# A change to a kernel

A Trainium2 kernel in raw Bass. Each change is traced through the code before it is run; then its result is given, and at the end why.

## The inputs

From the reference program:

~~~python
D_MODEL = 2048
BATCH = 1
SEQ = 256
DEPTH = 1
DEC_BATCH = 1
DEC_SEQ = 512
PAST_LEN = 128
MLA_HEADS = 8
Q_LORA = 512
KV_LORA = 256
QK_NOPE = 128
QK_ROPE = 64
QK_HEAD = QK_NOPE + QK_ROPE
V_HEAD = 128
MLA_WIDTH = MLA_HEADS * V_HEAD
ROPE_THETA = 10000.0
Q_BLOCK = 128
GDN_HEADS = 8
GDN_DK = 128
GDN_DV = 128
GDN_WIDTH = GDN_HEADS * GDN_DV
QKV_GDN = 2 * GDN_HEADS * GDN_DK + GDN_HEADS * GDN_DV
CONV_W = 5
CHUNK = 64
MIX_WIDTH = MLA_WIDTH + GDN_WIDTH
SPLITS = (Q_LORA, KV_LORA, QK_ROPE, QKV_GDN, GDN_WIDTH, GDN_HEADS, GDN_HEADS, GDN_HEADS, GDN_HEADS)
IN_COLS = Q_LORA + KV_LORA + QK_ROPE + QKV_GDN + GDN_WIDTH + 4 * GDN_HEADS
N_EXPERTS = 16
EXPERT_FF = 1024
CAPACITY_FACTOR = 2
EPS = 1e-6
kernel_name = "hybrid_mla_gdn_ec_encoder"
_drawn_inputs = setup_inputs
def setup_inputs(seed: int = 0) -> dict:
    key = jax.random.key(seed)
    ks = jax.random.split(key, 24)
    f32 = jnp.float32
    def nrm(k, shape, scale):
        return jax.random.normal(k, shape, f32) * scale
    def gain(k, n):
        return 1.0 + 0.02 * jax.random.normal(k, (DEPTH, n), f32)
    dt = jnp.exp(jax.random.uniform(ks[12], (2, DEPTH, GDN_HEADS), f32, math.log(1e-3), math.log(1e-1)))
    dt_bias = dt + jnp.log(-jnp.expm1(-dt))
    a_log = jnp.log(jax.random.uniform(ks[13], (2, DEPTH, GDN_HEADS), f32, 1.0, 16.0))
    return {
        "x_prompt": jax.random.normal(ks[0], (BATCH, SEQ, D_MODEL), f32),
        "x_sample": jax.random.normal(ks[1], (DEC_BATCH, DEC_SEQ, D_MODEL), f32),
        "norm1_g": gain(ks[2], D_MODEL),
        "w_in": nrm(ks[3], (DEPTH, D_MODEL, IN_COLS), D_MODEL ** -0.5),
        "q_a_norm_g": gain(ks[4], Q_LORA),
        "w_q_b": nrm(ks[5], (DEPTH, Q_LORA, MLA_HEADS * QK_HEAD), Q_LORA ** -0.5),
        "kv_a_norm_g": gain(ks[6], KV_LORA),
        "w_kv_b": nrm(ks[7], (DEPTH, KV_LORA, MLA_HEADS * (QK_NOPE + V_HEAD)), KV_LORA ** -0.5),
        "q_norm_g": gain(ks[8], QK_HEAD),
        "k_norm_g": gain(ks[9], QK_HEAD),
        "conv_w": nrm(ks[10], (DEPTH, CONV_W, QKV_GDN), CONV_W ** -0.5),
        "a_log_fwd": a_log[0],
        "a_log_bwd": a_log[1],
        "dt_bias_fwd": dt_bias[0],
        "dt_bias_bwd": dt_bias[1],
        "gdn_norm_g": gain(ks[11], GDN_DV),
        "w_o": nrm(ks[14], (DEPTH, MIX_WIDTH, D_MODEL), MIX_WIDTH ** -0.5),
        "norm2_g": gain(ks[15], D_MODEL),
        "w_router": nrm(ks[16], (DEPTH, D_MODEL, N_EXPERTS), D_MODEL ** -0.5),
        "w_gate": nrm(ks[17], (DEPTH, N_EXPERTS, D_MODEL, EXPERT_FF), D_MODEL ** -0.5),
        "w_up": nrm(ks[18], (DEPTH, N_EXPERTS, D_MODEL, EXPERT_FF), D_MODEL ** -0.5),
        "w_down": nrm(ks[19], (DEPTH, N_EXPERTS, EXPERT_FF, D_MODEL), EXPERT_FF ** -0.5),
    }
def setup_inputs(seed=0):
    import zlib
    import numpy as np
    out = dict(_drawn_inputs(seed))
    spreads = {}
    factors = {'norm1_g': 3.309,
     'q_a_norm_g': 8.0,
     'kv_a_norm_g': 8.0,
     'q_norm_g': 8.0,
     'k_norm_g': 8.0,
     'gdn_norm_g': 4.25,
     'norm2_g': 3.691}
    for name, (base, spread) in spreads.items():
        noise = np.random.default_rng([zlib.crc32(name.encode()), seed]).standard_normal(out[name].shape)
        drawn = base * np.exp(spread * noise) if base else spread * noise
        out[name] = __import__('jax').numpy.asarray(drawn.astype(out[name].dtype))
    for name, factor in factors.items():
        out[name] = (out[name] * factor).astype(out[name].dtype)
    return out
~~~

## The kernel

This version passes the check below. Parts that the changes do not touch are left out, as marked.

~~~python
import math
from contextlib import ExitStack
import numpy as np
import concourse.bass as bass
from concourse import mybir
F32 = mybir.dt.float32
U32 = mybir.dt.uint32
ALU = mybir.AluOpType
ACT = mybir.ActivationFunctionType
AX = mybir.AxisListType.X
P = 128
D = 2048
SP_, SS_ = 256, 512
T = SP_ + SS_
NT = T // P
TILES_P = SP_ // P
KD = D // P
QL, KVL, ROPE, NOPE, VH = 512, 256, 64, 128, 128
QH = NOPE + ROPE
HALF = ROPE // 2
# ... lines 21 to 26 left out
NE, FF = 16, 1024
CP, CS = 2 * SP_ // NE, 2 * SS_ // NE
CT = CP + CS
# ... lines 30 to 39 left out
N_PART = 6
# ... lines 41 to 83 left out
class Kernel:
    def __init__(self, nc, a, ctx):
        self.nc, self.a, self.ctx = nc, a, ctx
        self.psum = ctx.enter_context(nc.psum_tensor("psum", [P, 8, 512], F32))
        sb = self.sb
# ... lines 89 to 99 left out
    def sb(self, name, shape, dt=F32, ctx=None):
        return (ctx or self.ctx).enter_context(self.nc.sbuf_tensor(name, shape, dt))
    def sem(self, name, ctx=None):
        return (ctx or self.ctx).enter_context(self.nc.semaphore(name))
# ... lines 104 to 114 left out
    def __init__(self, eng, sem, base=0):
        self.eng, self.sem, self.base, self.n = eng, sem, base, 0
# ... lines 117 to 122 left out
def latents(k):
    nc, a, ps = k.nc, k.a, k.psum
# ... lines 125 to 127 left out
    k.ring = [flat[u // 3][:, 4096 * (u % 3):4096 * (u % 3) + 4096] for u in range(6)]
# ... lines 129 to 131 left out
    k.part = nc.dram_tensor("output_part", [N_PART, P, 512], F32).ap()
    k.wt = nc.dram_tensor("weight_sums", [4, 2, P, H * 512], F32).ap()
    k.slot = [k.wbuf[:, v // 2, H * (v % 2):H * (v % 2) + H, :] for v in range(4)]
    k.s_ring = [k.sem(f"unit_loaded{q}") for q in range(6)]
    k.ring_base = [16 * COMBOS] * 2 + [8 * COMBOS] * 2 + [0] * 2
# ... lines 137 to 140 left out
    sb = lambda n, s: k.sb(n, s, ctx=L)
# ... lines 142 to 145 left out
    k.rows = nc.dram_tensor("gate_rows", [2, NT, H, 2, P], F32).ap()
# ... lines 147 to 165 left out
    with ExitStack() as c:
        sb = lambda n, s: k.sb(n, s, ctx=c)
        sem = lambda n: k.sem(n, c)
# ... lines 169 to 197 left out
        s_first = sem("transpose_constants_loaded")
# ... lines 199 to 203 left out
        s_acc = sem("projection_done")
# ... lines 205 to 212 left out
        s_ga = sem("gate_scalar")
# ... lines 214 to 219 left out
        with block_ctx as block:
            @block.sync
            def _(sp):
# ... lines 223 to 226 left out
                def load_w(g):
                    if g >= 2:
                        sp.wait_ge(s_acc, NT * (g - 1))
# ... lines 230 to 238 left out
                def comb_load(u):
                    q, j, half = u // 4, (u // 2) % 2, u % 2
# ... lines 241 to 246 left out
                def comb_store(lo, hi):
                    for u in range(lo, hi):
                        q, j, half = u // 4, (u // 2) % 2, u % 2
# ... lines 250 to 255 left out
                sp.dma_start(k.square[:], a["square"][:, 0:5 * P]).then_inc(s_first, 16)
                sp.dma_start(n1g[:], a["norm1_g"].rearrange("o (p k) -> p (o k)", k=KD)).then_inc(s_first, 16)
# ... lines 258 to 292 left out
                sp.wait_ge(s_acc, 2 * NT + Z_AT[7, 2] + 1)
# ... lines 294 to 304 left out
            def _(act):
# ... lines 306 to 322 left out
                def latent(u, n):
                    acc = ps[:, u % 3, :]
                    act.wait_ge(s_acc, u + 1)
# ... lines 326 to 338 left out
                    nc.scalar.copy(abr[:, :, :, t], acc[:, NKV:NKV + 32].rearrange("p (k x) -> p k x", k=2)).then_inc(s_lat, 1)
# ... lines 340 to 349 left out
                nc.scalar.activation(gt[:, 1, :], gt[:, 1, :], ACT.Exp, scale=-1.0).then_inc(s_ga, 1)
                nc.scalar.activation(gt[:, 3, :], abr[:, 1].rearrange("p x t -> p (x t)"), ACT.Exp, scale=-1.0).then_inc(s_ga, 1)
                act.wait_ge(s_const, NCONST)
                nc.scalar.activation(alog[:], alog[:], ACT.Exp).then_inc(s_ga, 1)
                act.wait_ge(s_ga, 1)
                nc.scalar.activation(gt[:, 1, :], gt[:, 1, :], ACT.Ln, bias=1.0).then_inc(s_ga, 1)
# ... lines 356 to 363 left out
            def _(dve):
                st = Steps(dve, s_vec)
                st.done(nc.vector.memset(eps_sb[:], EPS))
                dve.wait_ge(s_first, 32)
# ... lines 368 to 387 left out
                def product(p, i):
                    n = Z_AT[p, i]
                    dve.wait_ge(s_acc, 2 * NT + n + 1)
# ... lines 391 to 422 left out
                dve.wait_ge(s_ga, 4)
# ... lines 424 to 491 left out
            def _(pool):
                st = Steps(pool, s_comb)
                for u in range(COMBOS):
                    w = comb[:, u % 2]
                    pool.wait_ge(s_cl[u % 2], 32 * (u // 2 + 1))
                    odd = w.rearrange("p (g h) c -> p g h c", h=2)[:, :, 1]
                    st.done(nc.gpsimd.tensor_tensor(w[:, 0:2], odd, w[:, 0:2], ALU.subtract))
                    st.settle()
                    st.done(nc.gpsimd.tensor_tensor(w[:, 3], w[:, 3], w[:, 0], ALU.subtract))
                    st.settle()
                    st.done(nc.gpsimd.tensor_tensor(w[:, 2], w[:, 2], w[:, 3], ALU.subtract))
            @block.tensor
            def _(pe):
                pe.wait_ge(s_first, 32)
# ... lines 506 to 514 left out
                def project(u, lo=0, hi=KD):
# ... lines 516 to 529 left out
                    if hi == KD:
                        last.then_inc(s_acc, 1)
# ... lines 532 to 553 left out
                def z_product(p, i):
                    n = Z_AT[p, i]
                    tokens = {1: a11, 2: a12, 3: zsum, 4: a22, 5: zsum, 6: zsum, 7: zsum}[p][i]
# ... lines 557 to 574 left out
                    for d in range(HK):
                        last = nc.tensor.matmul(ps[:, n % 3, :], tokens[:, d, :], weights[:, d, :], start=(d == 0), stop=(d == HK - 1))
                    last.then_inc(s_acc, 1)
# ... lines 578 to 594 left out
                    for i in range(3):
                        z_product(p, i)
                pe.wait_ge(s_gv, 7)
                pe.wait_ge(k.s_wa, 32)
# ... lines 599 to 604 stand in the diff
        last = nc.tensor.matmul(ps[:, 5, 0:2 * QH], k.qlT[:, kk, t * P:(t + 1) * P], k.wq[:, kk, :],
                                start=(kk == 0), stop=(kk == 3))
    last.then_inc(s_pq, 1)
    if wait_kv:
        wait_kv()
    for kk in range(2):
        last = nc.tensor.matmul(ps[:, 6, :], k.kvlT[:, kk, t * P:(t + 1) * P], k.wkv[:, kk, :],
                                start=(kk == 0), stop=(kk == 1))
    last.then_inc(s_pkv, 1)
def attention(k):
    nc, a, ps = k.nc, k.a, k.psum
    units = [(h, s, t) for h in range(2) for s in range(2) for t in range(*SEGS[s])]
    NU = len(units)
    N = HP * NU
    BATCHES = ([("q", h, b) for h in range(2) for b in range(2)] + [("k", h, b) for h in range(2) for b in range(2)]
               + [("kr", 0, b) for b in range(2)] + [("qr", 0, b) for b in range(2)])
    NB = len(BATCHES)
    BY_ACT, BY_DVE = (0, 1, 2, 3, 8, 9), (4, 5, 6, 7, 10, 11)
    last_unit = lambda g: max(u for u in range(NU) if 2 * units[u][0] + units[u][1] == g)
    GROUP_END = {last_unit(g): g for g in range(4)}
    with ExitStack() as c:
        sb = lambda n, s: k.sb(n, s, ctx=c)
        sem = lambda n: k.sem(n, c)
        wq, wkv = k.wq, k.wkv
        spare = k.wbuf[:, 1].rearrange("p k n -> p (k n)")
        pT = spare[:, 0:8 * SS_].rearrange("p (b j q) -> p b j q", b=2, j=4)
        qT = spare[:, 8 * SS_:8 * SS_ + 4 * T].rearrange("p (b h t) -> p b h t", b=2, h=2)
        kg = sb("kg", [P, NT, ROPE])
        gain = sb("gain", [P, 2, QH])
        slot = k.wg[:, 1].rearrange("p k n -> p (k n)")
# ... lines 635 to 666 left out
        s_ta = sem("mla_stored_scalar")
# ... lines 668 to 688 left out
        with nc.Block() as block:
            @block.sync
            def _(sp):
                sp.dma_start(gain[:, 0, :], a["q_norm_g"][0].partition_broadcast(P)).then_inc(s_c, 16)
                sp.dma_start(gain[:, 1, :], a["k_norm_g"][0].partition_broadcast(P)).then_inc(s_c, 16)
                sp.dma_start(gcol[:, 0:1], a["q_norm_g"][0, 0:NOPE].rearrange("(p o) -> p o", o=1)).then_inc(s_c, 16)
                sp.dma_start(gcol[:, 1:2], a["k_norm_g"][0, 0:NOPE].rearrange("(p o) -> p o", o=1)).then_inc(s_c, 16)
                def load_w(i):
                    sp.wait_ge(s_pq, i * NT)
                    sp.dma_start(wq[:], wq_d[:, :, i * 2 * QH:(i + 1) * 2 * QH]).then_inc(s_w, 16)
                    sp.wait_ge(s_pkv, i * NT)
                    sp.dma_start(wkv[:], wkv_d[:, :, i * 2 * (NOPE + VH):(i + 1) * 2 * (NOPE + VH)]).then_inc(s_w, 16)
                load_w(1)
                for m in range(3):
                    sp.wait_ge(s_zg, 3 + m + 1)
                    sp.dma_start(k.zs[Z_PAIRS[m][1], :, 0:512], pr[:, m, :]).then_inc(s_out, 16)
                for i in range(HP):
                    if i + 2 < HP:
                        load_w(i + 2)
                    sp.wait_ge(s_mix, 4 * (i + 1))
                    sp.dma_start(k.mix[2 * i:2 * i + 2].rearrange("h p t -> p h t"), mix_sb[:]).then_inc(s_out, 16)
                sp.wait_ge(s_out, HP * 16 + 48)
            @block.tensor
            def _(pe):
                def project(i, t):
                    n = i * NT + t
                    if t == 0:
                        pe.wait_ge(s_w, 32 * (i + 1))
                        if i:
                            pe.wait_ge(s_ta, 6 * i)
# ... lines 719 to 722 left out
                def transposes(i, b):
                    kind, h, half = BATCHES[b]
# ... lines 725 to 730 left out
                    elif i == 0 and b >= 4:
                        pe.wait_ge(s_ta, b - 3)
                    elif i and b < 6:
                        pe.wait_ge(s_ta, 6 * i + b - 1)
                    elif i and b < 10:
                        pe.wait_ge(s_tv, 6 * i + b - 5)
                    elif i:
                        pe.wait_ge(s_ta, 6 * i + b - 5)
# ... lines 739 to 749 left out
                def scores(n):
# ... lines 751 to 753 left out
                    if n % NU == 0:
                        pe.wait_ge(s_ta, 6 * (i + 1))
# ... lines 756 to 787 left out
                def first_qkv(lo, hi):
                    for step in range(lo, min(hi, 2 * KD)):
                        d = step % KD
                        if step == 0:
                            pe.wait_ge(k.s_wg[0], 16)
                            pe.wait_ge(s_ta, 6 * HP)
# ... lines 794 to 838 left out
            def _(dve):
# ... lines 840 to 860 left out
                def store(i, b):
                    kind, h, half = BATCHES[b]
                    dve.wait_ge(s_tp, i * NB + b + 1)
                    cols = slice(3 * half * P, 3 * half * P + 3 * P)
                    if kind == "qr":
                        nc.vector.tensor_copy(qrT[:, i % 2, cols], ps[:, turn_bank(i, b), 0:3 * P]).then_inc(s_tv, 1)
                    else:
                        nc.vector.tensor_scalar(kT[:, i % 2, h, cols], ps[:, turn_bank(i, b), 0:3 * P], gcol[:, 1:2], None, ALU.mult).then_inc(s_tv, 1)
# ... lines 869 to 942 left out
            def _(pool):
                pool.wait_ge(s_c, 64)
                st = Steps(pool, s_pool)
                for i in range(HP):
                    pool.wait_ge(s_sq, i * NT + NT)
                    qr = qraw[:, :, :, NOPE:]
                    st.done(nc.gpsimd.tensor_tensor(qr, qr, bcast(bcast(gain[:, 0, NOPE:], 1, 2), 1, NT), ALU.mult))
                    st.settle()
                    lo, hi = qr[..., 0:HALF], qr[..., HALF:]
                    st.done(nc.gpsimd.tensor_tensor(tmp[:, 0], lo, cos2, ALU.mult))
                    st.done(nc.gpsimd.tensor_tensor(tmp[:, 1], hi, sin2, ALU.mult))
                    st.settle()
                    if i:
                        pool.wait_ge(s_tp, NB * i)
                    st.done(nc.gpsimd.tensor_tensor(qrot[..., 0:HALF], tmp[:, 0], tmp[:, 1], ALU.subtract))
                    st.settle()
                    st.done(nc.gpsimd.tensor_tensor(tmp[:, 0], hi, cos2, ALU.mult))
                    st.done(nc.gpsimd.tensor_tensor(tmp[:, 1], lo, sin2, ALU.mult))
                    st.settle()
                    nc.gpsimd.tensor_tensor(qrot[..., HALF:], tmp[:, 0], tmp[:, 1], ALU.add).then_inc(s_qr, 1)
                    pool.wait_ge(s_qr, i + 1)
            @block.scalar
            def _(act):
# ... lines 966 to 998 left out
                def store(i, b):
                    kind, h, half = BATCHES[b]
                    act.wait_ge(s_tp, i * NB + b + 1)
                    cols = slice(3 * half * P, 3 * half * P + 3 * P)
                    if kind == "q":
                        nc.scalar.activation(qT[:, i % 2, h, cols], ps[:, turn_bank(i, b), 0:3 * P], ACT.Copy, scale=gcol[:, 0:1]).then_inc(s_ta, 1)
                    else:
                        if i:
                            act.wait_ge(s_sc, NU * i)
                        nc.scalar.copy(krT[0:ROPE, 0, cols], ps[0:ROPE, turn_bank(i, b), 0:3 * P])
                        nc.scalar.copy(krT[ROPE:P, 1, cols], ps[ROPE:P, turn_bank(i, b), 0:3 * P]).then_inc(s_ta, 1)
# ... lines 1010 to 1017 left out
                def store_probs(n):
# ... lines 1019 to 1024 left out
                    nc.scalar.copy(pT[:, g % 2, 0:w, q0:q0 + P], ps[:, 2 + n % 2, 0:w * P].rearrange("p (j q) -> p j q", q=P)).then_inc(s_ptc, 1)
# ... lines 1026 to 1073 left out
def deltanet(k):
    nc, a, ps = k.nc, k.a, k.psum
# ... lines 1076 to 1080 left out
    with ExitStack() as c:
        sb = lambda n, s: k.sb(n, s, ctx=c)
        sem = lambda n: k.sem(n, c)
# ... lines 1084 to 1167 left out
        part = [(pre, y)[o // 3][:].rearrange("p b n -> p (b n)")[:, 512 * (o % 3):512 * (o % 3) + 512] for o in range(N_PART)]
# ... lines 1169 to 1179 left out
        with nc.Block() as block:
            @block.sync
            def _(sp):
# ... lines 1183 to 1236 left out
            def _(pe):
# ... lines 1238 to 1288 left out
                def gram(i, r):
# ... lines 1290 to 1298 left out
                    for x in range(2):
                        tiles = group_tiles(2 * r + x)
                        for d in range(2):
                            cols = slice(tiles[d] * P, tiles[d] * P + P)
# ... lines 1303 to 1361 left out
                def output(i):
                    pe.wait_ge(s_on, i + 1)
                    pe.wait_ge(s_oc, (i + 1) * NG)
                    for b in range(4):
                        h, half = b // 2, b % 2
# ... lines 1367 to 1395 left out
                def round_(i, r):
                    c, more = 2 + r, i + 1 < HP
                    a, b = IN_LEVEL[r]
                    for lv in range(1, LV + 1):
                        at = (a + b) * (lv - 1)
# ... lines 1401 to 1456 left out
            def _(act):
                st = Steps(act, s_act)
                act.wait_ge(s_vec, 3)
                def copy_tile(i, c):
# ... lines 1461 to 1467 left out
                    nc.scalar.copy(pre[:, c % 2, 2 + SP_ + 4:2 + SP_ + 4 + SS_], ps[:, b, 0:SS_]).then_inc(s_copied, 1)
                    act.wait_ge(s_proj, n + 1)
                    nc.scalar.copy(pre[:, c % 2, 2:2 + SP_], ps[:, b + 1, 0:SP_]).then_inc(s_pre, 1)
                def silu(i, c):
# ... lines 1472 to 1482 left out
                    nc.scalar.activation(dst[:, SP_:T], y[:, c % 2, SP_ + 4:SP_ + 4 + SS_], ACT.Silu).then_inc(s_silu, 1)
# ... lines 1484 to 1499 left out
                def store_kv(i, b):
# ... lines 1501 to 1503 left out
                    nc.scalar.copy(dst[:, t:t + 2].rearrange("p t h c -> p (t h c)"), ps[:, bank, :]).then_inc(s_kvc, 1)
# ... lines 1505 to 1511 left out
                def vectors(i, g):
# ... lines 1513 to 1524 left out
                    row = rows[:, x, :, 0]
                    nc.scalar.activation(row, row, ACT.Exp).then_inc(s_eg, 1)
                def store_inverse(i, r, x):
                    act.wait_ge(s_tr[x], i * 3 + r + 1)
                    nc.scalar.copy(tinv[:, x].rearrange("p n c -> p (n c)"), ps[:, x, :]).then_inc(s_t[x], 1)
                def scan(i, g, part):
                    x, tiles = g % 2, group_tiles(g)
                    z = 4 + 2 * x
                    if part == 1:
                        act.wait_ge(s_vn, i * NG + g + 1)
                        nc.scalar.copy(vn[:].rearrange("p n c -> p (n c)"), ps[:, z + 1, :]).then_inc(s_vc, 1)
# ... lines 1536 to 1545 left out
                def store_output(i):
                    for b in range(4):
                        h, half = b // 2, b % 2
                        act.wait_ge(s_ot, i * 4 + b + 1)
                        dst = mix_sb[:, h] if i + 1 < HP else k.mixT[:, 2 * H - 2 + h]
                        nc.scalar.copy(dst[:, 3 * half * P:3 * (half + 1) * P], ps[:, 4 + b, 0:3 * P]).then_inc(s_om, 1)
# ... lines 1552 to 1627 left out
            def _(dve):
# ... lines 1629 to 1728 left out
                def copy_part(o):
# ... lines 1730 to 1732 left out
                    nc.vector.tensor_copy(part[o], ps[:, 2 + o % 2, :]).then_inc(s_pa, 1)
# ... lines 1734 to 1778 left out
            def _(pool):
# ... lines 1780 to 1828 left out
                for i in range(HP):
# ... lines 1830 to 1833 left out
                    for r in range(3):
# ... lines 1835 to 1839 left out
                        if r == 1 and i + 1 == HP:
                            pool.wait_ge(k.s_mix, 32)
                            for even, odd in PAIRS:
                                o = k.mixT[:, 0:H, odd * P:(odd + 1) * P]
                                nc.gpsimd.tensor_tensor(o, k.mixT[:, 0:H, even * P:(even + 1) * P], o, ALU.subtract).then_inc(s_convv, 1)
# ... lines 1845 to 1847 left out
def output_and_route(k):
    nc, a, ps = k.nc, k.a, k.psum
    R = k.route_ctx = k.ctx.enter_context(ExitStack())
    k.idx = k.sb("idx", [NE, CT], U32, R)
    k.idx_row = k.sb("idx_row", [1, NE * CT], U32, R)
    k.vals = k.sb("top_vals", [NE, CT], F32, R)
    k.idxf = k.sb("top_idx", [NE, CT], F32, R)
    k.s_ix = k.sem("indices_ready", R)
    k.x2 = k.sb("x2", [P, NT, D], F32, R)
# ... lines 1857 to 1863 stand in the diff
    UNIT = [u // 2 for u in range(24)] + [10, 11] + list(range(12, 22))
    PRODUCTS += [(p, j, 2) for p in (2, 6, 5, 3, 7, 4) for j in range(2)]
    NU = len(PRODUCTS)
    NV = UNIT[-1] + 1
    last_use = [max(u for u in range(NU) if UNIT[u] == v) for v in range(NV)]
# ... lines 1869 to 1880 left out
    with ExitStack() as c:
        sb = lambda n, s, dt=F32: k.sb(n, s, dt, c)
        sem = lambda n: k.sem(n, c)
        mixT, wo = k.mixT, k.wo
        x2 = k.x2
        xn = sb("xn", [P, 2, D])
        xnT = [k.mixT[:, :, t * P:(t + 1) * P] for t in ORDER]
        part = xn[:].rearrange("p b d -> p (b d)")[:, 0:N_PART * 512].rearrange("p (o c) -> p o c", c=512)
        sums = k.slot[3].rearrange("p q n -> p (q n)").rearrange("p (b x q c) -> p b x q c", b=2, x=2, q=H)
# ... lines 1890 to 1903 left out
        affT = sb("affT", [NE, T])
        left = sb("left", [NE, 2, SS_])
        vals, idxf = k.vals, k.idxf
        idx = k.idx
        idx_d = nc.dram_tensor("selected", [NE, CT], U32).ap()
# ... lines 1909 to 1911 left out
        s_acc = sem("output_projected")
        s_x2 = sem("residual_added")
# ... lines 1914 to 1919 left out
        s_td = sem("xnT_stored_vector")
        s_ta = sem("xnT_stored_scalar")
        s_lg = sem("logits")
        s_lm = sem("logit_max")
        s_le = sem("logit_exp")
        s_af = sem("affinity")
        s_at = sem("affinity_transposed")
        s_atc = sem("affinity_stored")
        s_xg = sem("last_tile_gained")
# ... lines 1929 to 1934 stand in the diff
            @block.sync
            def _(sp):
                def load_w(v):
                    u = UNIT.index(v)
                    p, j, _ = PRODUCTS[u]
                    if v >= 3:
                        sp.wait_ge(s_acc, last_use[v - 3] + 1)
# ... lines 1942 to 1945 left out
                    sp.dma_start(k.slot[v % 3], src).then_inc(s_w[v % 3], 16)
                def first_unit(u):
                    for x, src in enumerate(gate_unit(a, 0, u)):
                        sp.dma_start(k.ring[u][:, 2 * FF * x:2 * FF * x + 2 * FF], src).then_inc(k.s_ring[u], 16)
                def rows_out(o):
                    t = ORDER[o]
                    sp.wait_ge(s_x2, done_at[o] + 1)
                    sp.dma_start(k.y_rows(t), x2[:, t, :]).then_inc(s_out, 16)
                def indices_out(n, part):
                    sp.wait_ge(s_sel, n)
                    sp.dma_start(idx_d[:, part], idx[:, part]).then_inc(k.s_ga, 16)
                    sp.wait_ge(k.s_ga, 32 * n - 16)
                    sp.dma_start(k.idx_row.rearrange("o (e t) -> o e t", e=NE)[:, :, part],
                                 idx_d[:, part].unsqueeze(0)).then_inc(k.s_ga, 16)
# ... lines 1960 to 1965 left out
                sp.dma_start(part, k.part.rearrange("o p n -> p o n")).then_inc(k.s_mix, 16)
# ... lines 1967 to 1985 left out
                for v in range(NV - 3, NV):
                    sp.wait_ge(s_acc, last_use[v] + 1)
# ... lines 1988 to 1993 left out
            def _(pe):
                def accumulate(u):
# ... lines 1996 to 1999 left out
                    if u >= 3:
                        pe.wait_ge(s_x2, u - 2)
                    for q in range(NEAR if u < 2 else 0, H):
# ... lines 2003 to 2006 left out
                        if q == H - 1:
                            last.then_inc(s_acc, 1)
# ... lines 2009 to 2014 left out
                def transposes(o, b):
                    if b == 0:
                        pe.wait_ge(s_xn, o + 1)
                    if o:
                        pe.wait_ge((s_td, s_ta)[b % 2], 2 * o - 1 + b // 2)
# ... lines 2020 to 2023 left out
                def router(o, b):
                    if o == 0 and b == 0:
                        pe.wait_ge(s_r, 48)
                    elif b == 0:
                        pe.wait_ge(s_le, o)
                        if affinities[o]:
                            pe.wait_ge(s_atc, affinities[o])
                    pe.wait_ge((s_td, s_ta)[b % 2], 2 * o + 1 + b // 2)
# ... lines 2032 to 2036 left out
                def affinity(o):
                    pe.wait_ge(s_af, o + 1)
                    if o < NT - 1:
                        pe.wait_ge(s_le, routers[o])
# ... lines 2041 to 2043 left out
                def last_transposes(p):
                    j = SLICES[p]
                    pe.wait_ge(s_xg, p + 1)
                    pe.wait_ge((s_td, s_ta)[j % 2], 2 * (NT - 1) - 1 + j // 2)
# ... lines 2048 to 2051 left out
                def last_router(p):
                    if p == 0:
                        pe.wait_ge(s_x2, NU - 1)
                    if p < 3:
                        pe.wait_ge(s_ta, 2 * (NT - 1) + p + 1)
                    else:
                        pe.wait_ge(s_td, 2 * (NT - 1) + 1)
# ... lines 2059 to 2064 left out
                for u in range(NU):
# ... lines 2066 to 2073 left out
                affinity(NT - 1)
                pe.wait_ge(s_xn, NT)
                for b in range(4):
                    for j in range(4):
# ... lines 2078 to 2083 stand in the diff
                st.done(nc.vector.memset(eps_sb[:], EPS))
                def add(u):
                    p, j, i = PRODUCTS[u]
                    even, odd = PAIRS[i]
# ... lines 2088 to 2091 left out
                    if u:
                        dve.wait_ge(s_x2, u)
                    st.settle()
                    dve.wait_ge(s_acc, u + 1)
                    bank = ps[:, u % 3, :]
                    both = x2[:, odd, :].rearrange("p (h s c) -> p s h c", h=2, s=2)[:, j]
                    left, right = slice(512 * j, 512 * j + 512), slice(1024 + 512 * j, 1536 + 512 * j)
# ... lines 2099 to 2108 left out
                    last.then_inc(s_x2, 1)
                def add_part(u):
# ... lines 2111 to 2113 left out
                    dve.wait_ge(s_x2, u + 1)
# ... lines 2115 to 2141 left out
                def store(o):
                    for b in (0, 2):
                        dve.wait_ge(s_tp, 4 * o + b + 1)
                        nc.vector.tensor_copy(xnT[o][:, 4 * b:4 * b + 4, :], ps[:, 3 + b, :].rearrange("p (k c) -> p k c", k=4)).then_inc(s_td, 1)
                def softmax(o):
# ... lines 2147 to 2156 left out
                    dve.wait_ge(s_le, o + 1)
# ... lines 2158 to 2164 left out
                def top(c0, S, v0, lo, hi):
                    for r in range(lo, hi):
# ... lines 2167 to 2170 left out
                        st.done(nc.vector.max_index(idx[:, v0 + 8 * r:v0 + 8 * r + 8], v, src))
                        st.done(nc.vector.match_replace(o, v, src, -1.0))
                        st.settle()
                def gain(u):
# ... lines 2175 to 2177 left out
                    dve.wait_ge(s_x2, u + 1)
# ... lines 2179 to 2182 left out
                for u in range(NU):
# ... lines 2184 to 2186 left out
                    if u >= NU - 4:
# ... lines 2188 to 2193 left out
                        sum4(0)
                        sum4(1)
                    if u == 16:
                        sum2(2)
# ... lines 2198 to 2203 stand in the diff
                        norm(done_at.index(u))
                    if u in AFFINITY:
                        store_affinity(AFFINITY[u])
                    if u == 29:
                        dve.wait_ge(s_atc, NT - 2)
                        top(SP_, SS_, 0, 0, 3)
                    if u == 30:
                        top(SP_, SS_, 0, 3, 6)
                    if u == 31:
                        top(SP_, SS_, 0, 6, CS // 8)
                        nc.vector.tensor_copy(idxf[:, 0:CS], idx[:, 0:CS]).then_inc(s_sel, 1)
# ... lines 2215 to 2218 left out
                j = SLICES[3]
                nc.vector.tensor_copy(xgT[:, 4 * j:4 * j + 4, :].rearrange("p k c -> p (k c)"), ps[:, 3 + j, :]).then_inc(s_td, 1)
                softmax(NT - 1)
                store_affinity(NT - 1)
# ... lines 2223 to 2228 stand in the diff
                st = Steps(act, s_act, k.act_steps)
                act.wait_ge(s_vec, 1)
                def square(u):
                    t, j = FINAL[u]
                    act.wait_ge(s_x2, u + 1)
# ... lines 2234 to 2243 left out
                def store(o):
                    for b in (1, 3):
                        act.wait_ge(s_tp, 4 * o + b + 1)
                        nc.scalar.copy(xnT[o][:, 4 * b:4 * b + 4, :], ps[:, 3 + b, :].rearrange("p (k c) -> p k c", k=4)).then_inc(s_ta, 1)
                def exponent(o):
# ... lines 2249 to 2251 left out
                    nc.scalar.activation(aff[:, t, :], logits(o), ACT.Exp, bias=lmax[:, t:t + 1],
                                         accum_out=lsum[:, t:t + 1], **scale).then_inc(s_le, 1)
                def store_last(p):
                    j = SLICES[p]
                    act.wait_ge(s_tp, 4 * (NT - 1) + p + 1)
                    nc.scalar.copy(xgT[:, 4 * j:4 * j + 4, :].rearrange("p k c -> p (k c)"), ps[:, 3 + j, :]).then_inc(s_ta, 1)
# ... lines 2258 to 2264 left out
                for u in range(NU):
                    if u in TURN:
                        store(TURN[u])
                    if u == NU - 1:
                        for p in range(3):
# ... lines 2270 to 2275 stand in the diff
                        rms(done_at.index(u))
                rms(NT - 1)
                norm_last()
                exponent(NT - 1)
# ... lines 2280 to 2296 stand in the diff
        gate = sb("gate", [P, G])
        gates = sb("gates", [P, G, NE])
        quarter = sb("quarter_rows", [P, G, NE], U32)
        sq = sb("scatter_rows", [P, G], U32)
        rep = sb("replicated", [NE, 2, G, J, 32])
        s_w = k.s_ring
        s_u = sem("unit_used")
        s_ix, s_ga = k.s_ix, k.s_ga
        s_tx = sem("routes_transposed")
        s_xa = sem("tokens_picked_scalar")
        s_xd = sem("tokens_picked_vector")
# ... lines 2308 to 2311 left out
        s_h = sem("hidden")
        s_gc = sem("gate_column")
# ... lines 2314 to 2318 left out
        down_d = a["w_down"][0].rearrange("e (k p) n -> e p k n", p=P)
        y_s = a["y_sample"][0].rearrange("t (j c) -> (t j) c", j=J)
        y_p = a["y_prompt"][0].rearrange("t (j c) -> (t j) c", j=J)
        loaded = lambda e, w: k.ring_base[w % RING] + e * 64 + 32 * (w // RING + 1)
# ... lines 2323 to 2334 stand in the diff
                def room(e, w):
                    wait_apart(sync, s_u, used(e, w) - RING, k)
                    wait_apart(sync, s_w[w % RING], loaded(e, w) - 32, k)
                def load_up(ex, e, w0, u0=0):
                    for u in range(u0, 8):
                        w = w0 + u
                        if w >= RING:
                            room(e, w)
                        for x, d in enumerate((gate_d, up_d)):
                            src = d[bass.ds(ex, 1), :, 2 * u:2 * u + 2, :].rearrange("o p k f -> (o p) (k f)")
                            sync.dma_start(ring[w % RING][:, 2 * FF * x:2 * FF * x + 2 * FF], src).then_inc(s_w[w % RING], 16)
                def load_down(ex, e, w0):
                    for q in range(4):
                        w = w0 + q
                        room(e, w)
                        for x in range(2):
                            src = down_d[bass.ds(ex, 1), :, 2 * q + x, :].rearrange("o p n -> (o p) n")
                            sync.dma_start(ring[w % RING][:, D * x:D * x + D], src).then_inc(s_w[w % RING], 16)
                load_up(0, 0, 0, PRELOADED)
                with sync.Fori(0, NE - 1) as e:
                    load_up(e + 1, e, 8)
                    load_down(e, e, 16)
                load_down(NE - 1, NE - 1, 8)
            @block.tensor
            def _(pe):
                def transpose_h(ex):
                    pe.wait_ge(s_h, ex + 1)
                    for b in range(2):
# ... lines 2363 to 2377 stand in the diff
                            q = 2 * u + kk
                            for g in range(G):
                                for j in range(J):
                                    last = nc.tensor.matmul(ps[32 * j:32 * j + 32, g, :].rearrange("p (x n) -> p x n", x=2),
                                                            xeT[:, half, q, 32 * g:32 * g + 32], m[:, :, kk, 256 * j:256 * j + 256],
                                                            start=(q == 0), stop=(q == KD - 1))
                        last.then_inc(s_u, 1)
                def down(ex, e, w0):
                    pe.wait_ge(s_ha, ex + 1)
                    pe.wait_ge(s_hd, ex + 1)
                    for u in range(4):
                        w = w0 + u
                        pe.wait_ge(s_w[w % RING], loaded(e, w))
                        m = ring[w % RING].rearrange("p (k n) -> p k n", k=2)
                        for kk in range(2):
                            f = 2 * u + kk
                            for g in range(G):
                                if f == 0:
                                    pe.wait_ge(s_ye, ex * G + g + 1)
                                for j in range(J):
# ... lines 2398 to 2410 stand in the diff
                        up(e + 1, e, 8, 1 - x)
                        transpose_h(e)
                        down(e, e, 16)
                up(NE - 1, NE - 2, 8, 1)
                transpose_h(NE - 2)
                down(NE - 2, NE - 2, 16)
                transpose_h(NE - 1)
                down(NE - 1, NE - 1, 8)
            @block.scalar
# ... lines 2420 to 2426 stand in the diff
                def silu(ex, gates_used):
# ... lines 2428 to 2434 stand in the diff
                    for x in range(2):
                        e = pair * 2 + x
                        pick_tokens(e + 2, x)
                        store_h(e)
                        act.wait_ge(s_th, e * 2 + 2)
                        silu(e + 1, used(e, 15))
                store_h(NE - 2)
                act.wait_ge(s_th, 2 * NE - 2)
                silu(NE - 1, used(NE - 2, 15))
                store_h(NE - 1)
# ... lines 2445 to 2451 stand in the diff
                def multiply(ex, ups_used):
                    dve.wait_ge(s_u, ups_used)
                    dve.wait_ge(s_sg, ex + 1)
                    nc.vector.tensor_tensor(h[:], h[:], ps[:, 0:G, 256:512], ALU.mult).then_inc(s_h, 1)
                def output(ex, e, w0):
                    dve.wait_ge(s_ye, ex * G + G)
                    nc.vector.tensor_copy(gate[:].unsqueeze(2), gates[:, :, bass.ds(ex, 1)]).then_inc(s_gc, 1)
                    dve.wait_ge(s_gc, ex + 3)
                    dve.wait_ge(s_free, ex + 1)
                    dve.wait_ge(s_u, used(e, w0 + 3))
                    for g in range(G):
                        nc.vector.tensor_scalar(ye[:, g, :], ps[:, 3 + g, :], gate[:, g:g + 1], None, ALU.mult).then_inc(s_ye, 1)
# ... lines 2464 to 2476 stand in the diff
                        e = pair * 2 + x
                        pick_tokens(e + 2, x)
                        store_h(e)
                        multiply(e + 1, used(e, 15))
                        output(e, e, 16)
                store_h(NE - 2)
                multiply(NE - 1, used(NE - 2, 15))
                output(NE - 2, NE - 2, 16)
                store_h(NE - 1)
                output(NE - 1, NE - 1, 8)
            @block.gpsimd
# ... lines 2488 to 2494 stand in the diff
                    for g in range(G):
                        wait_apart(pool, s_ye, ex * G + G + g + 1, k)
                        nc.gpsimd.indirect_dma_start(y_s if 32 * g < CS else y_p, bass.IndirectOffsetOnAxis(ap=sq[:, g:g + 1], axis=0),
                                                     ye[:, g, :], None, compute_op=ALU.add).then_inc(s_sc, 16)
# ... lines 2499 to 2505 stand in the diff
                    for x in range(2):
                        e = pair * 2 + x
                        pool.wait_ge(s_u, e * UNITS + 8)
                        pick_tokens(e + 2, x)
                        scatter(e, e)
                scatter(NE - 2, NE - 2)
                scatter(NE - 1, NE - 1)
# ... lines 2513 to 2515 left out
_OUTS = {"y_prompt": (1, SP_, D), "y_sample": (1, SS_, D)}
# ... lines 2517 to 2534 left out
~~~

## The check

Each version is built for the chip and then run in the instruction-level simulator with its race detector on. The run must end, and the outputs must be finite and agree with the reference within bounds. A version can fail by a data race, a semaphore race, a deadlock, NaN or inf, wrong values, a read of memory that it has not written, or a refusal by the build. The simulator fills memory that was never written with NaN and refuses most reads of bytes that still belong to an earlier tile.

## Change 1, to the kernel above

~~~diff
--- before.py
+++ after.py
@@ -599,6 +599,25 @@
                 project_mla(k, 0, k.s_pq, k.s_pkv)
                 for d in range(Z_STAYED):
                     nc.tensor.matmul(ps[:, 3, :], a22[0][:, d, :], b21[:, d, :], start=(d == 0), stop=False)
+PICKED = (slice(0, 32), slice(32, CS), slice(CS, CT))
+HEAD = 3
+def pick(k, eng, copy, row, ex, half, lo, hi):
+    for t in range(lo, hi):
+        n, cols = (SS_, slice(SP_, T)) if t < CS else (SP_, slice(0, SP_))
+        at = row[0:1, t:t + 1] if ex is None else row[0:1, bass.ds(ex * CT + t, 1)]
+        r = eng.value_load(at, min_val=0, max_val=n - 1)
+        last = copy(k.xeT[:, half, :, t:t + 1], k.mixT[:, :, cols][:, :, bass.ds(r, 1)])
+    return last
+def expert_unit(k, u, groups):
+    m = k.ring[u].rearrange("p (x k f) -> p x k f", x=2, k=2)
+    for kk in range(2):
+        q = 2 * u + kk
+        for g in groups:
+            for j in range(4):
+                last = k.nc.tensor.matmul(k.psum[32 * j:32 * j + 32, g, :].rearrange("p (x n) -> p x n", x=2),
+                                          k.xeT[:, 0, q, 32 * g:32 * g + 32], m[:, :, kk, 256 * j:256 * j + 256],
+                                          start=(q == 0), stop=(q == KD - 1))
+    return last
 def project_mla(k, t, s_pq, s_pkv, wait_kv=None):
     nc, ps = k.nc, k.psum
     for kk in range(4):
@@ -1857,7 +1876,12 @@
     for u, (even, odd) in enumerate(PAIRS):
         k.ring[3 + u] = k.x2[:, even:odd + 1].rearrange("p t d -> p (t d)")
     k.s_ga = k.sem("indices_in_row", R)
+    k.s_first = k.sem("first_sample_tokens_picked", R)
+    k.s_rest = k.sem("first_prompt_tokens_picked", R)
+    k.xeT = k.slot[3].rearrange("p q n -> p (q n)")[:, 0:2 * KD * CT].rearrange("p (b k t) -> p b k t", b=2, k=KD)
     GR = 4
+    BY_POOL, BY_ACT, BY_DVE = (0, 43), (43, 55), (55, CS)
+    SUMS_READ = 32
     ORDER = [3, 5, 2, 4, 0, 1]
     SLICES = [2, 3, 0, 1]
     PRODUCTS = [(p, j, i) for p in (7, 6, 5, 3, 4, 2) for j in range(2) for i in range(2)]
@@ -1929,6 +1953,7 @@
         s_sel = sem("selected")
         s_vec = sem("route_vector_step")
         s_act = k.s_act
+        ALL_TURNED = 2 * (NT - 1) + 3 + 4
         loads_to = lambda v: 16 * (v // 3 + (1 if v % 3 == 2 else 2))
         rows_to = 16 * (HP - 1 + N_PART)
         with nc.Block() as block:
@@ -2078,6 +2103,22 @@
                         m = 4 * b + j
                         last = nc.tensor.transpose(ps[:, 3 + b, j * P:(j + 1) * P], xn[:, 0, m * P:(m + 1) * P], k.ident)
                     last.then_inc(s_tp, 1)
+                pe.wait_ge(k.s_first, 3)
+                pe.wait_ge(s_x2, NU - 2)
+                pe.wait_ge(s_le, NT)
+                for u in range(HEAD):
+                    pe.wait_ge(k.s_ring[u], k.ring_base[u] + 32)
+                    expert_unit(k, u, (0, 1))
+            @block.gpsimd
+            def _(pool):
+                pool.wait_ge(s_sel, 1)
+                pool.wait_ge(s_acc, SUMS_READ)
+                pool.wait_ge(s_td, 8)
+                pool.wait_ge(s_ta, 8)
+                pick(k, pool, nc.gpsimd.tensor_copy, idx, None, 0, *BY_POOL).then_inc(k.s_first, 1)
+                pool.wait_ge(s_sel, 2)
+                pool.wait_ge(s_ta, ALL_TURNED)
+                pick(k, pool, nc.gpsimd.tensor_copy, idx, None, 0, CT - 10, CT).then_inc(k.s_rest, 1)
             @block.vector
             def _(dve):
                 st = Steps(dve, s_vec)
@@ -2198,6 +2239,12 @@
                         sum1(2)
                     if u == 27:
                         sum4(2)
+                    if u == NU - 3:
+                        dve.wait_ge(s_sel, 1)
+                        dve.wait_ge(s_acc, SUMS_READ)
+                        dve.wait_ge(s_ta, 8)
+                        dve.wait_ge(s_td, 8)
+                        pick(k, dve, nc.vector.tensor_copy, idx, None, 0, *BY_DVE).then_inc(k.s_first, 1)
                     if u in ROUTE:
                         softmax(ROUTE[u])
                     if u in done_at[0:NT - 1]:
@@ -2223,6 +2270,9 @@
                 dve.wait_ge(s_atc, NT)
                 top(0, SP_, CS, 0, CP // 8)
                 nc.vector.tensor_copy(idxf[:, CS:CT], idx[:, CS:CT]).then_inc(s_sel, 1)
+                dve.wait_ge(s_sel, 2)
+                dve.wait_ge(s_ta, ALL_TURNED)
+                pick(k, dve, nc.vector.tensor_copy, idx, None, 0, CS, CS + 11).then_inc(k.s_rest, 1)
             @block.scalar
             def _(act):
                 act.preload_act_table_set(TABLES)
@@ -2270,6 +2320,12 @@
                             store_last(p)
                     if u in FINAL:
                         square(u)
+                    if u == NU - 3:
+                        act.wait_ge(s_sel, 1)
+                        act.wait_ge(s_acc, SUMS_READ)
+                        act.wait_ge(s_td, 8)
+                        act.wait_ge(s_ta, 8)
+                        pick(k, act, nc.scalar.copy, idx, None, 0, *BY_ACT).then_inc(k.s_first, 1)
                     if u in ROUTE:
                         exponent(ROUTE[u])
                     if u in done_at[0:NT - 1]:
@@ -2280,17 +2336,18 @@
                 for b in range(4):
                     act.wait_ge(s_tp, 4 * NT + b + 1)
                     nc.scalar.copy(xnT[NT - 1][:, 4 * b:4 * b + 4, :], ps[:, 3 + b, :].rearrange("p (k c) -> p k c", k=4)).then_inc(s_ta, 1)
+                act.wait_ge(s_sel, 2)
+                act.wait_ge(s_ta, ALL_TURNED)
+                pick(k, act, nc.scalar.copy, idx, None, 0, CS + 11, CS + 22).then_inc(k.s_rest, 1)
 def moe(k):
     nc, a, ps = k.nc, k.a, k.psum
     UNITS, RING = 12, 6
     G, J = CT // 32, 4
-    PICKED = (slice(0, 32), slice(32, CS), slice(CS, CT))
     with ExitStack() as c:
         sb = lambda n, s, dt=F32: k.sb(n, s, dt, c)
         sem = lambda n: k.sem(n, c)
         ring = k.ring
-        xeT = sb("xeT", [P, 2, KD, CT])
-        tokens = [k.mixT[:, :, SP_:T], k.mixT[:, :, SP_:T], k.mixT[:, :, 0:SP_]]
+        xeT = k.xeT
         h = sb("h", [P, G, FF // J])
         hT = sb("hT", [P, FF // P, CT])
         ye = sb("ye", [P, G, D // J])
@@ -2323,12 +2380,6 @@
         hidden = lambda b: hT[:].rearrange("p (j b) (g t) -> p b g j t", b=2, t=32)[:, b]
         turned = lambda b: ps[:, 6 + b, 0:G * P].rearrange("p (g j t) -> p g j t", g=G, j=J)
         used = lambda e, w: e * UNITS + w + 1
-        def pick(eng, copy, which, ex, half):
-            part, n = PICKED[which], SP_ if which == 2 else SS_
-            for t in range(part.start, part.stop):
-                r = eng.value_load(k.idx_row[0:1, bass.ds(ex * CT + t, 1)], min_val=0, max_val=n - 1)
-                last = copy(xeT[:, half, :, t:t + 1], tokens[which][:, :, bass.ds(r, 1)])
-            return last
         with nc.Block() as block:
             @block.sync
             def _(sync):
@@ -2363,15 +2414,14 @@
                         for g in range(G):
                             last = nc.tensor.transpose(ps[:, 6 + b, g * P:(g + 1) * P], h[:, g, b * P:(b + 1) * P], k.ident)
                         last.then_inc(s_th, 1)
-                def up(ex, e, w0, half):
-                    for u in range(8):
+                def up(ex, e, w0, half, u0=0):
+                    for u in range(u0, 8):
                         w = w0 + u
-                        if u == 0:
-                            pe.wait_ge(s_xa, ex + 1)
-                            pe.wait_ge(s_xd, ex + 1)
-                            pe.wait_ge(s_ga, ex + 65)
-                            if w0:
-                                pe.wait_ge(s_h, ex)
+                        if u == 0 and w0:
+                            pe.wait_ge(s_xa, ex)
+                            pe.wait_ge(s_xd, ex)
+                            pe.wait_ge(s_ga, ex + 64)
+                            pe.wait_ge(s_h, ex)
                         pe.wait_ge(s_w[w % RING], loaded(e, w))
                         m = ring[w % RING].rearrange("p (x k f) -> p x k f", x=2, k=2)
                         for kk in range(2):
@@ -2398,13 +2448,16 @@
                                     last = nc.tensor.matmul(ps[32 * j:32 * j + 32, 3 + g, :], hT[:, f, 32 * g:32 * g + 32],
                                                             m[:, kk, 512 * j:512 * j + 512], start=(f == 0), stop=(f == 7))
                         last.then_inc(s_u, 1)
+                pe.wait_ge(k.s_rest, 3)
+                for u in range(HEAD):
+                    expert_unit(k, u, (2,)).then_inc(s_u, 1)
+                up(0, 0, 0, 0, HEAD)
                 pe.wait_ge(s_gc, 1)
                 for which in range(2):
                     for g in range(G):
-                        last = nc.tensor.transpose(ps[:, 0, (which * G + g) * NE:(which * G + g + 1) * NE],
+                        last = nc.tensor.transpose(ps[:, 3, (which * G + g) * NE:(which * G + g + 1) * NE],
                                                    rep[:, which, g].rearrange("e j t -> e (j t)"), k.ident[0:NE, 0:NE])
                 last.then_inc(s_tx, 1)
-                up(0, 0, 0, 0)
                 with pe.Fori(0, NE // 2 - 1) as pair:
                     for x in range(2):
                         e = pair * 2 + x
@@ -2420,7 +2473,7 @@
             def _(act):
                 act.preload_act_table_set("silu_and_others")
                 def pick_tokens(ex, half):
-                    pick(act, nc.scalar.copy, 0, ex, half).then_inc(s_xa, 1)
+                    pick(k, act, nc.scalar.copy, k.idx_row, ex, half, PICKED[0].start, PICKED[0].stop).then_inc(s_xa, 1)
                 def store_h(ex):
                     act.wait_ge(s_th, ex * 2 + 1)
                     nc.scalar.copy(hidden(0), turned(0)).then_inc(s_ha, 1)
@@ -2428,7 +2481,6 @@
                     act.wait_ge(s_u, gates_used)
                     nc.scalar.activation(h[:], ps[:, 0:G, 0:256], ACT.Silu).then_inc(s_sg, 1)
                 act.wait_ge(s_ga, 64)
-                pick_tokens(0, 0)
                 pick_tokens(1, 1)
                 silu(0, 8)
                 with act.Fori(0, NE // 2 - 1) as pair:
@@ -2445,7 +2497,7 @@
             @block.vector
             def _(dve):
                 def pick_tokens(ex, half):
-                    pick(dve, nc.vector.tensor_copy, 1, ex, half).then_inc(s_xd, 1)
+                    pick(k, dve, nc.vector.tensor_copy, k.idx_row, ex, half, PICKED[1].start, PICKED[1].stop).then_inc(s_xd, 1)
                 def store_h(ex):
                     dve.wait_ge(s_th, ex * 2 + 2)
                     nc.vector.tensor_copy(hidden(1), turned(1)).then_inc(s_hd, 1)
@@ -2464,13 +2516,13 @@
                 for j in range(J):
                     nc.vector.tensor_scalar(rep[:, 0, :, j, :], k.idxf[:].rearrange("e (g t) -> e g t", t=32), float(J), float(j), ALU.mult, ALU.add)
                 nc.vector.tensor_copy(rep[:, 1], bcast(k.vals[:].rearrange("e (g t) -> e g t", t=32), 2, J)).then_inc(s_gc, 1)
+                dve.wait_ge(s_ga, 64)
+                pick_tokens(1, 1)
                 dve.wait_ge(s_tx, 1)
-                nc.vector.tensor_copy(quarter[:].rearrange("p g e -> p (g e)"), ps[:, 0, 0:G * NE])
-                nc.vector.tensor_copy(gates[:].rearrange("p g e -> p (g e)"), ps[:, 0, G * NE:2 * G * NE]).then_inc(s_gc, 1)
+                nc.vector.tensor_copy(quarter[:].rearrange("p g e -> p (g e)"), ps[:, 3, 0:G * NE])
+                nc.vector.tensor_copy(gates[:].rearrange("p g e -> p (g e)"), ps[:, 3, G * NE:2 * G * NE]).then_inc(s_gc, 1)
+                dve.wait_ge(s_gc, 2)
                 dve.sem_inc(s_ye, G)
-                dve.wait_ge(s_ga, 64)
-                pick_tokens(0, 0)
-                pick_tokens(1, 1)
                 multiply(0, 8)
                 with dve.Fori(0, NE // 2 - 1) as pair:
                     for x in range(2):
@@ -2488,7 +2540,7 @@
             def _(pool):
                 pool.sem_inc(s_free, 1)
                 def pick_tokens(ex, half):
-                    pick(pool, nc.gpsimd.tensor_copy, 2, ex, half).then_inc(s_ga, 1)
+                    pick(k, pool, nc.gpsimd.tensor_copy, k.idx_row, ex, half, PICKED[2].start, PICKED[2].stop).then_inc(s_ga, 1)
                 def scatter(ex, before):
                     nc.gpsimd.tensor_copy(sq[:].unsqueeze(2), quarter[:, :, bass.ds(ex, 1)]).then_inc(s_ix, 1)
                     pool.wait_ge(s_ix, before + 1)
@@ -2499,7 +2551,6 @@
                     pool.wait_ge(s_sc, ex * 16 * G + 16 * G)
                     pool.sem_inc(s_free, 1)
                 pool.wait_ge(s_ga, 64)
-                pick_tokens(0, 0)
                 pick_tokens(1, 1)
                 pool.wait_ge(s_gc, 2)
                 with pool.Fori(0, NE // 2 - 1) as pair:
~~~

### Trace

**1. Hunks in order.**
- Module level: `PICKED`, `HEAD = 3`, `pick` (register load, then a `[P,16,1]` copy from `k.mixT` to `k.xeT`), and `expert_unit` (units of ring `u`, banks `g`).
- Route setup: semaphores `k.s_first` and `k.s_rest`; `k.xeT` becomes a view of `k.slot[3]`; token splits 0–43, 43–55, 55–64; `SUMS_READ = 32`; `ALL_TURNED`.
- Route PE: three units into banks 0 and 1.
- Route Pool, DVE, ACT: picks of expert 0, sample part then prompt part.
- moe: the own `xeT`, `tokens` and local `pick` go away. `up` gains `u0`, and its `u == 0` waits now apply only with `w0`. PE does bank 2 for units 0–2, then `up` from 3. The `rep` transposes move from bank 0 to bank 3, after `up`.
- moe ACT, DVE, Pool: `pick_tokens(0, 0)` is removed. DVE reorders its copies, adds `wait_ge(s_gc, 2)` and moves `sem_inc(s_ye, G)`.

**2. Does xeT fit?** `k.slot[v]` is `wbuf[:, v // 2, H * (v % 2):..., :]`. `sums` views slot 3 as `(q n)`, which with H = 8 is 4096 floats. xeT takes 2·16·96 = 3072, so the slice fits. Removing the moe allocation only frees space.

**3. Are the sums dead at s_acc 32?** Slot 3 holds `sums` during the route. PRODUCTS 24–35 are p = 2, 6, 5, 3, 7, 4, two each: u = 24,25; 26,27; 28,29; 30,31; 32,33; 34,35. The tail of `deltanet` stores even − odd in place in mixT (`ALU.subtract` into `o`). That is the operand of product 7, so products 5, 6 and 3 are the ones that need `sum1`, `sum2` and `sum4`. The last, p = 3, ends at u = 31, which gives s_acc = 32. The operand lines of `accumulate` are left out, but the printed `sum1(2)`, `sum2(2)` and `sum4(2)` calls and the absence of a 7th sum agree. `load_w` writes only `k.slot[v % 3]`, never slot 3. The home of `xgT` is left out.

**4. Are the source tokens ready?** ORDER is [3,5,2,4,0,1], so sample tiles are o = 0..3. `store(o)` gives two increments each on s_td and s_ta, so 8 and 8 cover them. For prompt tiles, o = 4 brings 10 and 10. Then `store_last` adds three (13) and the last four ACT copies reach 17 = 2·5+3+4. Of s_ta and s_td, the prompt picks wait only on s_ta (17). Are DVE's writes for o = 4 (s_td 9 and 10) ordered too? PE's `router(4, b)` waits for s_td 9 and 10 before the final transposes, whose s_tp the ACT copies await. That chain orders them.

**5. Indices.** `idx[0:1, t]` is expert 0. DVE writes it with settled steps, then `tensor_copy(idxf...)` raises s_sel to 1 at u = 31, and to 2 after the prompt `top`. Every picker waits on s_sel. Values are segment-relative: t < CS uses columns SP_..T, and t ≥ CS uses 0..SP_, as the removed `tokens` did. Coverage is 0–43, 43–55, 55–64, then 64–75 (DVE), 75–86 (ACT), 86–96 (Pool): all 96, without overlap. Two lots of three increments meet the waits for 3.

**6. Can the waits at u = NU − 3 = 33 hang?** ACT waits for s_sel 1, which DVE gives at u = 31 without needing ACT's u = 33. DVE waits for s_ta 8. Its own `wait_ge(s_atc, NT - 2)` at u = 29 already means four affinities were stored, hence four routers ran, hence ACT's stores 0–3 preceded. s_acc 32 needs only adds up to u = 29. Neither wait is circular.

**7. Banks 0 and 1 in the route.** Product u uses bank u % 3: u = 33 bank 0, 34 bank 1, 35 bank 2. Is `wait_ge(s_x2, NU - 2)` = 34 too small for bank 1, last read by add(34)? `last_router(0)` already waits on s_x2 35 earlier in the same queue, so add(34) is done. That wait suggests the last logits lie in bank 1; their readers end by s_le = NT, which PE awaits. The bank of `affinity(NT - 1)` is left out, and no wait for s_atc NT precedes the new matmuls.

**8. Ring units 0–2.** The route's PE loop waits before `expert_unit` for `ring_base[u] + 32`, which equals `loaded(0, u)`. `first_unit` gives exactly two increments of 16. `load_up(0, 0, 0, PRELOADED)` skips the preloaded units; its value and the `first_unit` calls are left out. Ring 3 to 5 lie in x2, and HEAD stops before them. A reload of ring 0 (w = 6) waits for s_u 1, which is now raised by the moe bank-2 call, after banks 0 and 1 on the same queue.

**9. Accumulation.** For q = 0, each bank × quadrant (g, j) gets one `start`; q = 1..5 add. Banks 0 and 1 then rest over the block boundary. The moe's first PE work touches bank 2 only, then `up(..., HEAD)` runs q = 6..15. Would the `rep` transposes clear the bits, since the Trainium skill's PSUM page says a first matmul clears the whole bank's bits on its quadrants? They now go to bank 3 and run after `up`. Banks 0–2 stay whole.

**10. Bank 3 in moe.** The transposes take 2·3·16 = 96 columns. DVE copies them, waits for s_gc 2, then raises s_ye by 3. `down(0)` waits for s_ye ≥ 1 before bank 3, so the reads come first.

**11. Counts.** s_u: 3 from `expert_unit` plus 5 from `up` = 8, as `silu(0, 8)` and `multiply(0, 8)` need. The removed first pick lowers each count by one. For ex = 1 PE waits for s_xa 1, s_xd 1, s_ga 65, met by `pick_tokens(1, 1)`. For ex = 2 it waits for 2, 2, 66, met by the picks at e = 0; ex = 15 needs 15, given by the pick at e = 13. Pool's `s_u ≥ e*UNITS + 8` still guards half 0 at e = 0. s_gc goes 1, 2, then 3 for `wait_ge(s_gc, ex + 3)`.

**12. Hang check at moe start.** DVE waits for s_tx 1. PE reaches it after s_gc 1, which DVE gave first, and after loads that need s_u ≤ 2. PE then waits for s_h 1, which DVE gives after s_tx. ACT needs only s_ga 64 and s_u 8. Pool waits for s_gc 2. Everything advances.

**13. Operands.** The Pool copies read and write SBUF only. Per-engine register loads with a dynamic last index already run on all three engines. The copies keep the `[P,16,1]` form.

**14. Weighing.** No printed line yields a fault. The riskiest new accesses are the writes into slot 3, closed by `wait_ge(s_acc, SUMS_READ)`, and the early matmuls in bank 1, closed by s_x2 ≥ 35 in `last_router` and by s_le. What remains open is hidden placement of `xgT` and of the last affinity, and the value of `PRELOADED` with the `first_unit` calls. The forecast is that the version passes.

Verdict before the run: it passes the check (chance of passing: 79 in 100).

### Result

The version passed the check. It also gave the right result on a Trainium2 chip.

## Why change 1 passed

A near version failed with a semaphore race:

~~~text
SemaphoreRace: Activation (I-14312) increments semaphore 219:first_tokens_picked from 4 to 5 and is not ordered after PE (I-12249)'s wait for it >= 3, which can be met by Pool (I-12988) (incremented it to 3) and also by this update: on hardware the wait may pass after either.
~~~

From that version to this one:

~~~diff
--- before.py
+++ after.py
@@ -1877,5 +1877,6 @@
         k.ring[3 + u] = k.x2[:, even:odd + 1].rearrange("p t d -> p (t d)")
     k.s_ga = k.sem("indices_in_row", R)
-    k.s_first = k.sem("first_tokens_picked", R)
+    k.s_first = k.sem("first_sample_tokens_picked", R)
+    k.s_rest = k.sem("first_prompt_tokens_picked", R)
     k.xeT = k.slot[3].rearrange("p q n -> p (q n)")[:, 0:2 * KD * CT].rearrange("p (b k t) -> p b k t", b=2, k=KD)
     GR = 4
@@ -2118,5 +2119,5 @@
                 pool.wait_ge(s_sel, 2)
                 pool.wait_ge(s_ta, ALL_TURNED)
-                pick(k, pool, nc.gpsimd.tensor_copy, idx, None, 0, CT - 10, CT).then_inc(k.s_first, 1)
+                pick(k, pool, nc.gpsimd.tensor_copy, idx, None, 0, CT - 10, CT).then_inc(k.s_rest, 1)
             @block.vector
             def _(dve):
@@ -2272,5 +2273,5 @@
                 dve.wait_ge(s_sel, 2)
                 dve.wait_ge(s_ta, ALL_TURNED)
-                pick(k, dve, nc.vector.tensor_copy, idx, None, 0, CS, CS + 11).then_inc(k.s_first, 1)
+                pick(k, dve, nc.vector.tensor_copy, idx, None, 0, CS, CS + 11).then_inc(k.s_rest, 1)
             @block.scalar
             def _(act):
@@ -2338,5 +2339,5 @@
                 act.wait_ge(s_sel, 2)
                 act.wait_ge(s_ta, ALL_TURNED)
-                pick(k, act, nc.scalar.copy, idx, None, 0, CS + 11, CS + 22).then_inc(k.s_first, 1)
+                pick(k, act, nc.scalar.copy, idx, None, 0, CS + 11, CS + 22).then_inc(k.s_rest, 1)
 def moe(k):
     nc, a, ps = k.nc, k.a, k.psum
@@ -2448,5 +2449,5 @@
                                                             m[:, kk, 512 * j:512 * j + 512], start=(f == 0), stop=(f == 7))
                         last.then_inc(s_u, 1)
-                pe.wait_ge(k.s_first, 6)
+                pe.wait_ge(k.s_rest, 3)
                 for u in range(HEAD):
                     expert_unit(k, u, (2,)).then_inc(s_u, 1)
~~~

The fragile place is PE's `pe.wait_ge(k.s_first, 3)` before `expert_unit(k, u, (0, 1))`. Its three increments must be the sample picks of Pool, DVE and ACT, which fill columns 0 to 63 of `k.xeT`.

In the near version the three prompt picks also incremented `first_tokens_picked`. ACT's prompt pick waits for `s_sel` 2 and `s_ta` 17. No printed wait puts it after Pool's sample pick or after PE's wait. So the count could reach 3 from DVE's and ACT's sample picks plus one prompt pick, with Pool's columns 0 to 42 still unwritten. That interleaving is read from the code; not run.

The message reports exactly this: Activation (I-14312) goes from 4 to 5, unordered after PE (I-12249)'s wait for 3, which Pool (I-12988) can also meet. The rule behind the message: an increment that a wait does not count, and that can meet the wait in place of one that it counts, must be ordered after that wait or after the increments that it counts.

Here the prompt picks increment `k.s_rest`, and the later block waits for `k.s_rest` 3. Only three increments target each semaphore, so each wait needs all of its own. The slot 3 writes are held by `wait_ge(s_acc, SUMS_READ)`.

The trace in hindsight. The forecast was right. Step 5 decided the semaphore question, but only by count: "Two lots of three increments meet the waits for 3". It never asked why two semaphores are needed, and step 14 names slot 3 and bank 1 as the riskiest accesses instead.

Step 6 is off by one in "s_acc 32 needs only adds up to u = 29": `accumulate(31)` waits for `s_x2` 29, which is adds 0 to 28. Its conclusion stands.

Step 3's matching of sums to products and step 7's place of `last_router` and of the logits rested on left-out lines. The pass settles for the simulator the doubts over `xgT`, the last affinity's bank and `PRELOADED`. The chip run gave the right result but proves no ordering.

To carry over. When several engines signal two successive phases to one waiting engine, check whether a second-phase increment can arrive before the first phase's wait has passed and while a first-phase increment is still missing. If it can, a shared counter lets that wait pass with one engine's first-phase work missing.
